# Feed-forward Strassen–Winograd products: new product order, with the T4 product merged into accumulator group A

A Trainium2 kernel in Tile, reviewed for correctness before it was run.

## The reference

~~~python
import math
import jax
import jax.numpy as jnp
from jax import lax
import numpy as np
D_MODEL = 1024
BATCH = 1
SEQ = 2048
DEPTH = 1
DEC_BATCH = 8
DEC_SEQ = 8
PAST_LEN = 16384
PAGE_SIZE = 128
MIX_WIDTH = D_MODEL
HGRN_WIDTH = MIX_WIDTH // 2
CONV_WIDTH = MIX_WIDTH - HGRN_WIDTH
HGRN_HEAD_DIM = 128
HGRN_HEADS = HGRN_WIDTH // HGRN_HEAD_DIM
CONV_K = 3
D_FF = 4 * D_MODEL
CHUNK = 64
PROJ_WIDTH = 4 * HGRN_WIDTH + 3 * CONV_WIDTH
SPLITS = (HGRN_WIDTH, 2 * HGRN_WIDTH, 3 * HGRN_WIDTH, 4 * HGRN_WIDTH,
          4 * HGRN_WIDTH + CONV_WIDTH, 4 * HGRN_WIDTH + 2 * CONV_WIDTH)
ALPHA = float((2 * DEPTH) ** 0.25)
BETA = float((8 * DEPTH) ** -0.25)
LN_EPS = 1e-5
RMS_EPS = 1e-6
kernel_name = "hgrn2_shortconv_hybrid_step"
def _layer_norm(x, g, b):
    xf = x.astype(jnp.float32)
    mu = jnp.mean(xf, axis=-1, keepdims=True)
    xc = xf - mu
    var = jnp.mean(xc * xc, axis=-1, keepdims=True)
    y = xc * lax.rsqrt(var + LN_EPS) * g.astype(jnp.float32) + b.astype(jnp.float32)
    return y.astype(x.dtype)
def _hgrn2(q, log_f, k, v, s0):
    bsz, t_len, n_h, d_k = q.shape
    d_v = v.shape[-1]
    c = math.gcd(t_len, CHUNK)
    n = t_len // c
    def to_chunks(a):
        return jnp.moveaxis(a.reshape(bsz, n, c, *a.shape[2:]), 1, 0)
    causal = jnp.tril(jnp.ones((c, c), dtype=bool))[None, :, :, None, None]
    def step(s_prev, inp):
        qc, lfc, kc, vc = inp
        b = jnp.cumsum(lfc, axis=1)
        o_inter = jnp.einsum('bthk,bhkv->bthv', qc * jnp.exp(b), s_prev)
        diff = b[:, :, None] - b[:, None, :]
        decay = jnp.exp(jnp.where(causal, diff, -jnp.inf))
        scores = jnp.einsum('bthk,btshk,bshk->bhts', qc, decay, kc)
        o_intra = jnp.einsum('bhts,bshv->bthv', scores, vc)
        b_last = b[:, -1]
        k_dec = kc * jnp.exp(b_last[:, None] - b)
        s_new = jnp.exp(b_last)[..., None] * s_prev + jnp.einsum('bshk,bshv->bhkv', k_dec, vc)
        return s_new, o_inter + o_intra
    s_fin, o = lax.scan(step, s0, (to_chunks(q), to_chunks(log_f), to_chunks(k), to_chunks(v)))
    o = jnp.moveaxis(o, 0, 1).reshape(bsz, t_len, n_h, d_v)
    return o, s_fin
def _layer(x, s_hgrn, conv_buf, lb, w_in, conv_w, onorm_g, w_out,
           ln1_g, ln1_b, w_ff1, w_ff2, ln2_g, ln2_b):
    bsz, t_len, _ = x.shape
    f32 = jnp.float32
    proj = jnp.einsum('btd,dp->btp', x, w_in)
    q, f_pre, i_val, g, gate_b, gate_c, h = jnp.split(proj, SPLITS, axis=-1)
    shp = (bsz, t_len, HGRN_HEADS, HGRN_HEAD_DIM)
    qh = jax.nn.silu(q.astype(f32)).reshape(shp)
    lbh = lb.reshape(HGRN_HEADS, HGRN_HEAD_DIM)
    log_f = jnp.logaddexp(jnp.log(lbh), jnp.log1p(-lbh) + jax.nn.log_sigmoid(f_pre.astype(f32).reshape(shp)))
    kh = -jnp.expm1(log_f)
    vh = i_val.astype(f32).reshape(shp)
    o, s_new = _hgrn2(qh, log_f, kh, vh, s_hgrn.astype(f32))
    o = o * lax.rsqrt(jnp.mean(o * o, axis=-1, keepdims=True) + RMS_EPS)
    o = o.reshape(bsz, t_len, HGRN_WIDTH) * onorm_g.astype(f32) * jax.nn.silu(g.astype(f32))
    u = gate_c * h
    full = jnp.concatenate([conv_buf.astype(u.dtype), u], axis=1)
    conv_out = sum(conv_w[j] * full[:, j:j + t_len] for j in range(CONV_K))
    yc = gate_b * conv_out
    new_buf = full[:, t_len:]
    mix = jnp.einsum('btm,md->btd', jnp.concatenate([o.astype(x.dtype), yc], axis=-1), w_out)
    x = _layer_norm(ALPHA * x + mix, ln1_g, ln1_b)
    hid = jnp.square(jax.nn.relu(jnp.einsum('btd,df->btf', x, w_ff1)))
    x = _layer_norm(ALPHA * x + jnp.einsum('btf,fd->btd', hid, w_ff2), ln2_g, ln2_b)
    return x, s_new, new_buf
def setup_inputs(seed: int = 0) -> dict:
    key = jax.random.key(seed)
    ks = jax.random.split(key, 16)
    nrm = jax.random.normal
    x_prompt = nrm(ks[0], (BATCH, SEQ, D_MODEL), jnp.float32)
    x_sample = nrm(ks[1], (DEC_BATCH, DEC_SEQ, D_MODEL), jnp.float32)
    state_hgrn = 0.5 * nrm(ks[2], (DEPTH, DEC_BATCH, HGRN_HEADS, HGRN_HEAD_DIM, HGRN_HEAD_DIM), jnp.float32)
    state_conv = 0.5 * nrm(ks[3], (DEPTH, DEC_BATCH, CONV_K - 1, CONV_WIDTH), jnp.float32)
    col_scale = jnp.concatenate([
        jnp.ones((2 * HGRN_WIDTH,), jnp.float32), jnp.full((HGRN_WIDTH,), BETA, jnp.float32),
        jnp.ones((HGRN_WIDTH + 2 * CONV_WIDTH,), jnp.float32), jnp.full((CONV_WIDTH,), BETA, jnp.float32)])
    w_in = nrm(ks[4], (DEPTH, D_MODEL, PROJ_WIDTH), jnp.float32) * (D_MODEL ** -0.5) * col_scale
    lb_logits = nrm(ks[5], (DEPTH, HGRN_WIDTH), jnp.float32)
    conv_w = nrm(ks[6], (DEPTH, CONV_K, CONV_WIDTH), jnp.float32) * (CONV_K ** -0.5)
    onorm_g = 1.0 + 0.01 * nrm(ks[7], (DEPTH, HGRN_WIDTH), jnp.float32)
    w_out = nrm(ks[8], (DEPTH, MIX_WIDTH, D_MODEL), jnp.float32) * (MIX_WIDTH ** -0.5) * BETA
    ln1_g = 1.0 + 0.01 * nrm(ks[9], (DEPTH, D_MODEL), jnp.float32)
    ln1_b = 0.01 * nrm(ks[10], (DEPTH, D_MODEL), jnp.float32)
    w_ff1 = nrm(ks[11], (DEPTH, D_MODEL, D_FF), jnp.float32) * (D_MODEL ** -0.5) * BETA
    w_ff2 = nrm(ks[12], (DEPTH, D_FF, D_MODEL), jnp.float32) * (D_FF ** -0.5) * BETA
    ln2_g = 1.0 + 0.01 * nrm(ks[13], (DEPTH, D_MODEL), jnp.float32)
    ln2_b = 0.01 * nrm(ks[14], (DEPTH, D_MODEL), jnp.float32)
    return {"x_prompt": x_prompt, "x_sample": x_sample,
            "state_hgrn": state_hgrn, "state_conv": state_conv,
            "w_in": w_in, "lb_logits": lb_logits, "conv_w": conv_w, "onorm_g": onorm_g,
            "w_out": w_out, "ln1_g": ln1_g, "ln1_b": ln1_b,
            "w_ff1": w_ff1, "w_ff2": w_ff2, "ln2_g": ln2_g, "ln2_b": ln2_b}
def reference(x_prompt, x_sample, state_hgrn, state_conv, w_in, lb_logits, conv_w, onorm_g,
              w_out, ln1_g, ln1_b, w_ff1, w_ff2, ln2_g, ln2_b):
    p = jax.nn.softmax(lb_logits.astype(jnp.float32), axis=0)
    cum = jnp.cumsum(p, axis=0)
    lower_bounds = cum - cum[0:1]
    yp, ys = x_prompt, x_sample
    hp_list, cp_list, hs_list, cs_list = [], [], [], []
    for l in range(DEPTH):
        weights = (w_in[l], conv_w[l], onorm_g[l], w_out[l], ln1_g[l], ln1_b[l],
                   w_ff1[l], w_ff2[l], ln2_g[l], ln2_b[l])
        s0 = jnp.zeros((BATCH, HGRN_HEADS, HGRN_HEAD_DIM, HGRN_HEAD_DIM), jnp.float32)
        b0 = jnp.zeros((BATCH, CONV_K - 1, CONV_WIDTH), x_prompt.dtype)
        yp, hp, cp = _layer(yp, s0, b0, lower_bounds[l], *weights)
        ys, hs, cs = _layer(ys, state_hgrn[l], state_conv[l], lower_bounds[l], *weights)
        hp_list.append(hp.astype(x_prompt.dtype))
        cp_list.append(cp.astype(x_prompt.dtype))
        hs_list.append(hs.astype(state_hgrn.dtype))
        cs_list.append(cs.astype(state_conv.dtype))
    new_hgrn_prompt = jnp.stack(hp_list, axis=0)
    new_conv_prompt = jnp.stack(cp_list, axis=0)
    new_hgrn_sample = jnp.stack(hs_list, axis=0)
    new_conv_sample = jnp.stack(cs_list, axis=0)
    return (yp, ys, new_hgrn_prompt, new_conv_prompt, new_hgrn_sample, new_conv_sample)
_first_inputs = setup_inputs
def setup_inputs(seed=0):
    import zlib
    import numpy as np
    out = dict(_first_inputs(seed))
    spreads = {}
    factors = {}
    for name, (base, spread) in spreads.items():
        noise = np.random.default_rng([zlib.crc32(name.encode()), seed]).standard_normal(out[name].shape)
        drawn = base * np.exp(spread * noise) if base else spread * noise
        out[name] = jnp.asarray(drawn.astype(out[name].dtype))
    for name, factor in factors.items():
        out[name] = (out[name] * factor).astype(out[name].dtype)
    return out
_narrow_inputs = setup_inputs
def setup_inputs(seed=0):
    out = dict(_narrow_inputs(seed))
    wider = {'onorm_g': 12.0, 'ln1_g': 6.37, 'ln1_b': 6.49, 'ln2_g': 6.17, 'ln2_b': 6.46}
    for name, times in wider.items():
        mean = out[name].mean()
        out[name] = (mean + times * (out[name] - mean)).astype(out[name].dtype)
    return out
_drawn_inputs = setup_inputs
def setup_inputs(seed=0):
    import zlib
    import numpy as np
    out = dict(_drawn_inputs(seed))
    spreads = {}
    factors = {}
    for name, (base, spread) in spreads.items():
        noise = np.random.default_rng([zlib.crc32(name.encode()), seed]).standard_normal(out[name].shape)
        drawn = base * np.exp(spread * noise) if base else spread * noise
        out[name] = jnp.asarray(drawn.astype(out[name].dtype))
    for name, factor in factors.items():
        out[name] = (out[name] * factor).astype(out[name].dtype)
    return out
~~~

## The kernel before

This version passed the check below.

Parts that the change does not touch are left out, as marked.

~~~python
from contextlib import ExitStack
from itertools import chain
import numpy as np
import concourse.bass as bass
import concourse.tile as tile
from concourse import mybir
from concourse._compat import with_exitstack
F32 = mybir.dt.float32
F32R = mybir.dt.float32r
U8 = mybir.dt.uint8
AF = mybir.ActivationFunctionType
ALU = mybir.AluOpType
AX = mybir.AxisListType
P = 128
D = 1024
KT = D // P
SEQ = 2048
TB = 512
NB = SEQ // TB
NC = TB // P
NS = 64
SB = 1
NH = 4
NF = 32
FC = 4
ALPHA = float(2.0 ** 0.25)
LN_EPS = 1e-5
RMS_EPS = 1e-6
SLOT = TB + NS
NSLOT = 29
NCH = NF // FC
RAW = {"B11": 0, "B21": 1, "B12": 2, "B22": 3}
SUMS = ("T1", "T2", "T3", "T4")
PRODUCTS = (("T4", "D"), ("B11", "A"), ("B21", "C"), ("T2", "A"), ("T1", "B"), ("T3", "A"), ("B22", "B"))
SLOT_OF = {"B21": 3, "B11": 1, "T4": 2, "T2": 2, "T1": 1, "B22": 3, "T3": 0}
INTO = {"C": {"B21": ((2, 0, 1),)}, "D": {"T4": ((0, 0, 1),)},
        "A": {"B11": ((2, 0, 1),), "T2": ((2, 1, -1),), "T3": ((0, 1, -1), (0, 0, 1))},
        "B": {"T1": ((0, 1, -1),), "B22": ((2, 1, -1),)}}
SAMPLE = {"B21": (1, ((0, 1),)), "B11": (0, ((0, 1), (1, -1))), "T1": (0, ((1, 1),)), "B22": (1, ((1, 1),))}
X_PLACES = (("T4", 6), ("B11", 6), ("B21", 6), ("T3", 6), ("B22", 5))
QUARTER = {"B11": (0, 0), "B21": (1, 0), "B12": (0, 1), "B22": (1, 1)}
NPLAIN = 2
NPART = 4
SUMMED = {"T2": ("T4", 2, 0, 2), "T1": ("B11", 1, 2, 1), "B22": ("B21", 3, 2, 3)}
M_ORDER = (4, 5, 6, 7, 0, 1, 2, 3)
@with_exitstack
def hybrid_step(ctx, tc, a, o):
    nc = tc.nc
    v, s, g, te = nc.vector, nc.scalar, nc.gpsimd, nc.tensor
    cst = ctx.enter_context(tc.tile_pool(name="cst", bufs=1))
    pool = ctx.enter_context(tc.tile_pool(name="pool", bufs=1))
    scratch = ctx.enter_context(tc.tile_pool(name="scratch", bufs=1, space=bass.MemoryType.DRAM))
    psum = ctx.enter_context(tc.tile_pool(name="psum", bufs=8, space=bass.MemoryType.PSUM))
    count = [0]
    def new(shape, tag, bufs, dt=F32, of=None):
        count[0] += 1
        return (of or pool).tile(list(shape), dt, tag=tag, bufs=bufs, name=f"{tag}{count[0]}")
    phase = {}
    def enter(name):
        if phase:
            phase["pool"].__exit__(None, None, None)
        phase["in"] = name[0]
        phase["pool"] = tc.tile_pool(name=name, bufs=1, reuse_waits="tile")
        phase["of"] = phase["pool"].__enter__()
    def S(shape=(P, SLOT), dt=F32):
        assert phase["in"] == "m"
        return new(shape, "S", NSLOT, dt, phase["of"])
    def TMP():
        return S((P, 4, P)) if phase["in"] == "m" else new((P, 4, P), "tmp", 2, F32, phase["of"])
    def TOK(dt=F32):
        return new((P, D), "tok", 8, dt)
    def X():
        return [[new((P, 4, SLOT), "X", 4, F32R) for _ in range(2)] for _ in range(2)]
    def SM(shape):
        return new(shape, "sm", 16)
    def SQ(shape):
        return new(shape, "sq", 10, F32, phase["of"])
    def PS(shape=(P, 512)):
        count[0] += 1
        return psum.tile(list(shape), F32, tag="ps", bufs=8, name=f"ps{count[0]}")
    ident = cst.tile([P, P], F32, name="ident")
    masks = cst.tile([P, 7, NC * 64], U8, name="masks")
    ones = cst.tile([P, P], F32R, name="ones")
    smask = cst.tile([NS, 8], F32, name="smask")
    small = cst.tile([P, 36], F32, name="small")
    lnb = cst.tile([P, 2, D], F32, name="lnb")
    nhalf = cst.tile([P, NH], F32, name="nhalf")
    tick = cst.tile([P, 1], F32, name="tick")
    halo = cst.tile([P, 4, 2], F32, name="halo")
    lw = cst.tile([P, 6, NH], F32, name="lw")
    lbl, onorm, convw = small[:, 0:4], small[:, 4:8], small[:, 8:20]
    lngt, lnbt = small[:, 20:28], small[:, 28:36]
    lb, omlb = lw[:, 4, :], lw[:, 5, :]
    enter("m0")
    mask_f = S((P, 7, 64))
    def load_constants():
        nc.sync.dma_start(small, a["small"])
        nc.sync.dma_start(ident, a["ident"])
        nc.sync.dma_start(mask_f, a["masks"])
        nc.sync.dma_start(smask, a["smask"])
        g.memset(nhalf, -0.5)
        g.memset(halo, 0.0)
        g.memset(ones.bitcast(F32), 1.0)
    def constants():
        v.tensor_reduce(lw[:, 0, :], lbl.unsqueeze(2), axis=AX.X, op=ALU.max)
        v.tensor_tensor(lw[:, 1, :], lbl, lw[:, 0, :], ALU.subtract)
        s.activation(lw[:, 2, :], lw[:, 1, :], AF.Exp)
        v.tensor_reduce(lw[:, 3, :], lw[:, 2, :].unsqueeze(2), axis=AX.X, op=ALU.add)
        v.reciprocal(lw[:, 0, :], lw[:, 3, :])
        v.tensor_tensor(lw[:, 1, :], lw[:, 2, :], lw[:, 0, :], ALU.mult)
        v.tensor_tensor(lb, lw[:, 1, :], lw[:, 1, :], ALU.subtract)
        v.tensor_scalar(omlb, lb, -1.0, 1.0, ALU.mult, ALU.add)
        v.tensor_copy(masks.rearrange("p l (c t) -> p l c t", c=NC),
                      mask_f.unsqueeze(2).to_broadcast([P, 7, NC, 64]))
    later = []
    def flush():
        for _ in range(len(later)):
            later.pop(0)()
    def flush_all():
        while later:
            flush()
    def split(hi, lo, src):
        s.activation(hi, src, AF.Copy)
        later.append(lambda: v.tensor_tensor(lo, src, hi.bitcast(F32), ALU.subtract))
    units, handles, stages = [], {}, {}
    at = {"dma": 0, "split": 0}
    def add_unit(src, scale=None, cols=D, use=None, spare=False):
        units.append((src, scale, cols, use, spare))
        return len(units) - 1
    def unit_dma():
        src, _, cols, _, _ = units[at["dma"]]
        st = TOK() if at["dma"] < 6 else new((P, D), "st", 3)
        if at["dma"] < 2:
            for half in (slice(0, D // 2), slice(D // 2, D)):
                (nc.scalar if at["dma"] else nc.sync).dma_start(st[:, half], src[:, half])
        else:
            nc.sync.dma_start(st.rearrange("p (q x) -> p q x", q=2) if len(src.shape) == 3 else st[:, :cols], src)
        stages[at["dma"]] = st
        at["dma"] += 1
    def unit_split():
        i = at["split"]
        at["split"] += 1
        _, scale, _, use, spare = units[i]
        st = stages.pop(i)
        if use is not None:
            use(st)
            return
        wh = new((P, D), "wh", 4, F32R)
        if i == 0:
# ... lines 150 to 159 left out
        def low():
            wl = TOK(F32R) if spare else new((P, D), "wl", 4, F32R)
            if scale is None:
                v.tensor_tensor(wl, st, wh.bitcast(F32), ALU.subtract)
            else:
                v.scalar_tensor_tensor(wl, st, scale, wh.bitcast(F32), ALU.mult, ALU.subtract)
            handles[i] = (wh, wl)
        later.append(low)
    def ahead(i):
        flush()
# ... lines 170 to 211 left out
    def layer_norm2(z, n, dst):
# ... lines 213 to 215 left out
        def a2():
            v.scalar_tensor_tensor(z[:n], z[:n], st[0][:n, 12:13], lnb[:n, 0, :], ALU.subtract, ALU.mult)
        def a3():
            v.scalar_tensor_tensor(z[:n], z[:n], st[0][:n, 15:16], lnb[:n, 1, :], ALU.mult, ALU.add)
# ... lines 220 to 224 left out
    def x_units(b):
# ... lines 226 to 236 left out
        def use_s(st):
# ... lines 238 to 241 left out
            for i in range(2):
                hi, lo = (x[i][:, :, TB:TB + NS] for x in xt[b])
                split(hi, lo, src[:, 4 * i:4 * i + 4, :])
        return [(a["xt"][b, u], D, lambda st, u=u: use(st, u)) for u in range(4)] + ([(a["xst"], KT * NS, use_s)] if b == SB else [])
    def w_in(i):
        return add_unit(a["w_in"][i])
    sums1 = [{k: scratch.tile([P, 2, D // 2], F32, tag=f"{k}_a{c}", bufs=1, name=f"{k}_a{c}") for k in SUMS}
             for c in range(NCH)]
    sums = [{k: scratch.tile([P, D], F32, tag=f"{k}_b{c}", bufs=1, name=f"{k}_b{c}") for k in SUMS} for c in range(NCH)]
# ... lines 251 to 258 left out
    def make_sums(at, cs):
        for to, of, acc in (("T1", "B11", False), ("T3", "B22", False), ("T1", "B12", True), ("T3", "B12", True),
                            ("T2", "T3", False), ("T2", "B11", True), ("T4", "T2", False), ("T4", "B21", True)):
            for c in cs:
                if acc:
# ... lines 264 to 271 left out
    for b in range(NB):
# ... lines 273 to 287 left out
        for part in range(NCH // NPART):
            ff1, ff2 = [], []
            cs = range(part * NPART, (part + 1) * NPART)
            for c in cs:
                if b == 0 and NPLAIN <= c < NPART:
                    ff1 += [(f, c, add_unit(a["w_ff1"][f])) for f in range(c * FC, c * FC + FC)]
                elif c >= NPLAIN:
                    ff1 += [(step, c, add_unit(quarter1(c, step))) for step, _ in PRODUCTS]
            if b == NB - 1:
                cs = [c for c in cs if c < NCH - 1]
            for step, _ in PRODUCTS:
                for c in cs:
                    ff2.append((step, c, add_unit(quarter2(c, step))))
                    if (step, c) in X_PLACES and nx:
                        src, cols, use = nx.pop(0)
                        add_unit(src, cols=cols, use=use)
# ... lines 304 to 312 left out
    for b in range(NB):
        pl = plan[b]
        samp = b == SB
        ncols = TB + (NS if samp else 0)
        segs = [(0, 512)] if not samp else [(0, 256), (256, 320)]
        nt = NC + (1 if samp else 0)
        tsz = [P] * NC + ([NS] if samp else [])
        tcol = [c * P for c in range(nt)]
        if b > 0:
# ... lines 322 to 332 left out
        tot7 = SM((P, NH, NC))
        tot3 = SM((P, NH, 8)) if samp else None
        sscs, skds = {}, {}
        vg = {}
# ... lines 337 to 348 left out
        def m1():
            for i in range(8):
                h, isf = i // 2, i % 2
                banks = yield from ptile(pl["m1"][i])
                if not isf:
# ... lines 354 to 356 left out
                    def silu(h=h, q=q, sg=sg, banks=banks):
                        for (c0, n), ps in zip(segs, banks):
                            v.tensor_tensor(q[:, c0:c0 + n], ps[:, :n], sg[:, c0:c0 + n], ALU.mult)
                        qs[h] = q
                    later.append(silu)
                else:
                    sp, sn = S(), S()
# ... lines 364 to 369 left out
                    fs[h], ks[h] = sp, sn
                    later.append(lambda h=h: ready.append(h))
                yield
        def m2():
            for part in range(2):
# ... lines 375 to 388 left out
                for t in range(nt):
# ... lines 390 to 393 left out
                    if t == NC:
                        up = upper(banks[t])
                        def gate_s(z=z, up=up, ps=banks[t], part=part):
# ... lines 397 to 402 left out
                            gates.append(True)
                        later.append(gate_s)
                    elif part == 0:
                        s.activation(vg[t][:n, 0:512], banks[t][:n, :], AF.Copy)
                    else:
                        s.activation(vg[t][:n, 512:1024], banks[t][:n, :], AF.Sigmoid)
                        def gate(z=vg[t][:n, 512:1024], ps=banks[t][:n, :]):
                            v.tensor_tensor(z, ps, z, ALU.mult)
                            gates.append(True)
                        later.append(gate)
            xpair.clear()
        ych, ycl = [], []
        ycp = S((P, 4, P), F32R) if samp else None
        def m3():
            for ct in range(4):
# ... lines 418 to 438 left out
                def taps(t=t, u=u, us=us, w0=w0, w1=w1, w2=w2, ct=ct):
                    v.scalar_tensor_tensor(t[:, 0:TB], u[:, 1:1 + TB], w1, t[:, 0:TB], ALU.mult, ALU.add)
                    v.scalar_tensor_tensor(t[:, 0:TB], u[:, 2:2 + TB], w2, t[:, 0:TB], ALU.mult, ALU.add)
                    if samp:
                        ts_ = t[:, TB:TB + NS].rearrange("p (b t) -> p b t", t=8)
                        v.tensor_scalar(ts_, us[:, :, 0:8], w0, None, ALU.mult)
                        v.scalar_tensor_tensor(ts_, us[:, :, 1:9], w1, ts_, ALU.mult, ALU.add)
                        v.scalar_tensor_tensor(ts_, us[:, :, 2:10], w2, ts_, ALU.mult, ALU.add)
                        nc.gpsimd.dma_start(o["cs"][ct], us[:, :, 8:10])
                later.append(taps)
                yield
                banks = yield from ptile(pl["m3"][ct][2])
# ... lines 451 to 453 left out
                split(hi[:, :TB], lo[:, :TB], t[:, :TB])
                if samp:
                    split(ycp[:, ct, 0:NS], ycp[:, ct, NS:P], t[:, TB:ncols])
                ych.append(hi)
# ... lines 458 to 461 left out
        def head(h):
# ... lines 463 to 467 left out
            sch = sc.rearrange("p c t -> p (c t)")
            if samp:
                ssc = SQ((P, NS))
                sscs[h] = ssc
# ... lines 472 to 475 left out
            def sample_scores(lev):
                if not samp or lev > 2:
                    return
                ps = PS()
# ... lines 480 to 483 left out
                L = 1 << lev
# ... lines 485 to 491 left out
            def decay(lev):
                nonlocal cur, off, end
                L = 1 << lev
# ... lines 495 to 506 left out
                cur, off = tt, noff
                if samp and lev == 2:
                    v.tensor_copy(tot3[:, h, :], tt[:, noff + TB // 8:noff + TB // 8 + 8])
            class Sums:
# ... lines 511 to 519 left out
                def low(self):
                    self.lo = S((P, self.n), F32R)
                    v.tensor_tensor(self.lo, self.p, self.hi.bitcast(F32), ALU.subtract)
                def sums(self):
                    ps = PS()
# ... lines 525 to 553 left out
            for lev in range(2, 7):
                ps = PS((P, NC, P))
                L = 1 << lev
# ... lines 557 to 577 left out
            kds[h] = kd
            if samp:
                ps2 = PS()
                te.transpose(ps2[:NS, :P], k[:, TB:TB + NS], ident)
# ... lines 582 to 585 left out
        def out_stages(c, pso, n):
            ms = SM((P, 12))
            og = S((P, NH, P))
            for h in range(NH):
                s.activation(og[:n, h, :], pso[:n, h, :], AF.Square, scale=float(P ** -0.5),
                             accum_out=ms[:n, h:h + 1])
            yield
# ... lines 593 to 610 left out
        def chunks():
# ... lines 612 to 636 left out
            c = 0
            smp = sample() if samp else None
            while c < NC or live or smp:
                for gen in list(live):
                    if next(gen, 0) == 0:
                        live.remove(gen)
                if c < NC:
# ... lines 644 to 654 left out
                    c += 1
                elif smp:
                    r = next(smp, 0)
                    if r == 0:
                        smp = None
                    elif r is not None:
                        gen = out_stages(NC, r, NS)
                        next(gen)
# ... lines 663 to 702 left out
        def recur():
            live, nxt = [], 0
            while live or nxt < NH:
                if nxt < NH and nxt in ready:
                    live.append(head(nxt))
                    nxt += 1
# ... lines 709 to 726 left out
        for i, _ in enumerate(main()):
            rec_step()
            if b == 0 and i >= 6:
                if i == 6:
                    hold(ks[0][:, 0:1])
                next(making, 0)
                next(making, 0)
            if b == 1 and i % 2 == 0:
                next(making1, 0)
            if i >= 16 and i % (3 if samp else 4) == 0:
                rec_step()
            if i % 2 == 0:
# ... lines 739 to 747 left out
        def norm_steps(tl):
# ... lines 749 to 770 left out
                v.tensor_tensor(tmp[:, :, :n], tmp[:, :, :n], bt, ALU.add)
            def part(t, i):
                hi, lo = (x[i][:, :, tcol[t]:tcol[t] + tsz[t]] for x in x1g)
                split(hi, lo, tmps.pop((t, i))[:, :, :tsz[t]])
            at_ = 2
            for i, t in enumerate(tl):
                steps[i][0].append(lambda t=t: stats(t))
                steps[i + 1][0].append(lambda t=t: scale(t))
                for k in range(2):
                    steps[at_][1].append(lambda t=t, k=k: flip(t, k))
                    steps[at_ + 1][0].append(lambda t=t, k=k: part(t, k))
                    at_ += 1 if tsz[t] == P else k
            return steps
        lnq = []
        def before():
            if lnq:
                for f in lnq[0][0]:
                    f()
        def after():
            if lnq:
                fs = lnq.pop(0)[1]
                if fs:
                    flush()
                for f in fs:
                    f()
        def drain():
            while lnq:
                before()
                after()
                flush()
        def affine(t, dh):
            z = x1[t][:tsz[t], dh * 512:dh * 512 + 512]
            for i, op in enumerate((ALU.mult, ALU.add)):
                v.tensor_tensor(z, z, lnb[:tsz[t], i, dh * 512:dh * 512 + 512], op)
        def add_sum(z, bank, t, scaled):
            up = upper(bank) if t == NC else None
            if scaled:
                v.scalar_tensor_tensor(z, z, ALPHA, bank[:tsz[t], :], ALU.mult, ALU.add)
            else:
                v.tensor_tensor(z, z, bank[:tsz[t], :], ALU.add)
            if up is not None:
                v.tensor_tensor(z, z, up, ALU.add)
        held = []
        def twice(passes, i):
            us = passes[i]
            if i == 1:
                yield held.pop()
                ahead(us[min(2, len(us) - 1)][1] + 1)
                yield held.pop()
            for j, (x, u) in enumerate(us):
                w = weights(u, 1 if i == 0 and j == len(us) - 1 else 0)
                if i == 0 and j >= len(us) - 2:
                    held.append((x, w))
                yield x, w
        for ps_i, tl in enumerate(pl["tiles"]):
            for t in tl:
                n = tsz[t]
                x1[t] = TOK()
                src = a["x"][b * TB + t * P:b * TB + t * P + n, :] if t < NC else a["xs"]
                nc.sync.dma_start(x1[t][:n, :], src)
            banks = {(t, dh): PS() for t in tl for dh in range(2)}
            for i, (m, (wh, wl)) in enumerate(twice(pl["m4"], ps_i)):
                before()
                if m < 4:
                    while not all(t in cath for t in tl):
                        rec_step()
                    flush()
                for t in tl:
                    cs = slice(tcol[t], tcol[t] + P)
                    for dh in range(2):
                        ds_ = slice(dh * 512, dh * 512 + 512)
                        if t == NC:
                            mm_pair(banks[t, dh], cath[t][:, m, :] if m < 4 else ycp[:, m - 4, :],
                                    wh[:, ds_], wl[:, ds_], i == 0, i == 7)
                        else:
                            lh, ll = ((cath[t][:, m, :], catl[t][:, m, :]) if m < 4
                                      else (ych[m - 4][:, cs], ycl[m - 4][:, cs]))
                            mm3(banks[t, dh], lh, ll, wh[:, ds_], wl[:, ds_], i == 0, i == 7)
                rec_step()
                after()
            for t in tl:
                n = tsz[t]
                for dh in range(2):
                    ds_ = slice(dh * 512, dh * 512 + 512)
                    add_sum(x1[t][:n, ds_], banks[t, dh], t, True)
            drain()
            lnq += norm_steps(tl)
        cath, catl, ych, ycl = {}, {}, [], []
        flush_all()
        enter(f"f{b}")
        raw, hid, written = {}, {}, [0] * NCH
        def F(shape, tag, bufs, dt=F32):
            return new(shape, tag, bufs, dt, phase["of"])
        rs = {}
        def sample_values(c, f):
            part = c // NPART
            if part not in rs:
                rs[part] = TOK().rearrange("p (f t) -> p f t", t=NS)
            return rs[part][:, f % (NPART * FC):f % (NPART * FC) + 2, :]
        def values(c):
            if c not in raw:
                raw[c] = F((P, 4, 2, 256), "raw", NPART)
            return raw[c]
        def chunk_done(c):
            r = raw[c]
            later.append(lambda: v.tensor_tensor(r[:, 0], r[:, 1], r[:, 0], ALU.subtract))
        def ff1(f, w, sg):
            wh, wl = w
            before()
            c, odd, q = f // FC, f % FC // 2, f % 2
            r = values(c)[:, 2 * odd:2 * odd + 2, q, :]
            banks = [PS() for _ in sg]
            for k in range(KT):
                for (c0, n), ps in zip(sg, banks):
                    mm3(ps[:, :n], wh[:, k * P:(k + 1) * P], wl[:, k * P:(k + 1) * P],
                        x1h[k][:, c0:c0 + n], x1l[k][:, c0:c0 + n], k == 0, k == KT - 1)
            for (c0, n), ps in zip(sg, banks):
                m = min(c0 + n, TB) - c0
                z = r[:, c0 // 256:(c0 + m) // 256]
                s.activation(z, ps[:, :m].rearrange("p (s t) -> p s t", t=256), AF.Relu)
                s.activation(z, z, AF.Square)
                if n > m:
                    z = sample_values(c, f - q)[:, q, :]
                    s.activation(z, ps[:, m:n], AF.Relu)
                    s.activation(z, z, AF.Square)
                written[c] += n
            if written[c] == 4 * ncols:
                chunk_done(c)
            after()
        xq = {"B21": [x[1][:, :, 256:] for x in x1g], "B11": [x[0][:, :, 256:] for x in x1g],
              "T4": [x[1][:, :, 0:256] for x in x1g]}
        def sum_steps():
            (h0, h1), (l0, l1) = ([x[:, :, 0:256] for x in y] for y in x1g)
            sa = F((P, 2, 4, 256), "raw", NPART)
            s1, s2 = sa[:, 0], sa[:, 1]
            r1, r2 = xr[0][:, 0], xr[0][:, 1]
            def parts(key, src, wide, half, tiles):
                xq[key] = tiles
                split(*(x[:, :, 0:256] for x in tiles), src)
                if wide and samp:
                    for x, y in zip(tiles, x1g):
                        s.activation(x[:, :, 256:], y[half][:, :, TB:TB + NS].bitcast(F32), AF.Copy)
            def wide():
                return [F((P, 4, 256 + NS), "sw", 4, F32R) for _ in range(2)]
            v.tensor_tensor(s1, h1, h0, ALU.subtract)
            yield
            v.tensor_tensor(s1, s1, l1, ALU.add)
            v.tensor_tensor(s1, s1, l0, ALU.subtract)
            yield
            v.scalar_tensor_tensor(s2, s1, -1.0, r1, ALU.mult, ALU.subtract)
            parts("T2", s2, False, 0, [TOK(F32R).rearrange("p (k t) -> p k t", k=4) for _ in range(2)])
            yield
            parts("T1", s1, True, 0, wide())
            v.tensor_tensor(r1, r1, h0, ALU.subtract)
            yield
            v.tensor_tensor(r1, r1, l0, ALU.subtract)
            parts("T3", r1, False, 0, [F((P, 4, 256), "sn", 2, F32R) for _ in range(2)])
            yield
            v.scalar_tensor_tensor(r2, r2, -1.0, s2, ALU.mult, ALU.subtract)
            parts("B22", r2, True, 1, wide())
            xr.clear()
            yield
        def relu2(z):
            s.activation(z, z, AF.Relu)
            s.activation(z, z, AF.Square)
        fb = {}
        def ff1_product(step, c, w):
            wh, wl = w
            before()
            r = values(c)
            k = to[step]
            if k not in fb:
                if samp and k != "D":
                    fb[k] = [PS()[:, :256 + NS] for _ in range(2)]
                else:
                    ps = PS((P, 2, 256))
                    fb[k] = [ps[:, q, :] for q in range(2)] + [ps]
                first = True
            else:
                first = False
            banks_ = fb[k]
            xh_, xl_ = xq[step]
            n = 256 + NS if samp and step in SAMPLE else 256
            for kk in range(4):
                for q in range(2):
                    cs = slice(q * 512 + kk * P, q * 512 + kk * P + P)
                    mm3_on(banks_[q][:, :n], wh[:, cs], wl[:, cs], xh_[:, kk, :n], xl_[:, kk, :n],
                           first and kk == 0 and (q == 0 or len(banks_) == 2), kk == 3)
            def out(slot, op):
                pairs_ = [(r[:, slot], banks_[2])] if len(banks_) == 3 else [(r[:, slot, q], banks_[q][:, :256]) for q in range(2)]
                for z, ps in pairs_:
                    if op < 2:
                        s.activation(z, ps, AF.Copy, scale=(1.0, -1.0)[op])
                    else:
                        v.tensor_tensor(z, z, ps, (ALU.add, ALU.subtract)[op - 2])
            def sout(half, op):
                if samp:
                    z = sample_values(c, c * FC + 2 * half)
                    for q in range(2):
                        ps = banks_[q][:, 256:]
                        if op < 2:
                            s.activation(z[:, q, :], ps, AF.Copy, scale=(1.0, -1.0)[op])
                        else:
                            v.tensor_tensor(z[:, q, :], z[:, q, :], ps, ALU.add)
                    if op == 2:
                        later.append(lambda: relu2(z))
            if step == "T4":
                out(0, 0)
            elif step == "B11":
                out(1, 0)
                sout(0, 0)
                sout(1, 1)
            elif step == "B21":
                out(1, 2)
                sout(0, 2)
                later.append(lambda: relu2(r[:, 1]))
            elif step == "T2":
                out(3, 1)
            elif step == "T1":
                out(2, 1)
            elif step == "T3":
                out(2, 3)
                out(0, 2)
                later.append(lambda: relu2(r.rearrange("p (a b) q t -> p a b q t", b=2)[:, :, 0]))
            else:
                out(3, 3)
                sout(1, 2)
                later.append(lambda: relu2(r[:, 3]))
                fb.clear()
                if b < NB - 1 or c < NCH - 1:
                    later.append(lambda: chunk_done(c))
            after()
        to = dict(PRODUCTS)
        for f, w in twice(pl["f0"], 0):
            ff1(f, w, [(0, 256)])
        drain()
        flush()
        making_sums = sum_steps()
        for _ in range(6):
            lnq += [([lambda: next(making_sums, 0)], [])]
        for f, w in twice(pl["f0"], 1):
            ff1(f, w, [(256, ncols - 256)])
        drain()
        for t, dh in ((2, 0), (3, 0), (0, 0), (1, 0), (2, 1), (3, 1), (0, 1), (1, 1), (4, 0), (4, 1)):
            if t < nt:
                lnq += [([lambda t=t, dh=dh: affine(t, dh)], [])]
                if b and len(lnq) % 3 == 2:
                    lnq.append(([], []))
        queue = []
        def prepare():
            if not queue:
                return
            step, c = queue.pop(0)
            r = raw[c]
            x = r[:, SLOT_OF[step]]
            h, l = F((P, 2, 256), "h", 3, F32R), F((P, 2, 256), "l", 3, F32R)
            split(h, l, x)
            hid[step, c] = (h, l)
            if step in SUMMED:
                assert (step, c) in summed
            seen.add((step, c))
            if step == PRODUCTS[-1][0]:
                del raw[c]
        summed, seen, sumq = set(), set(), []
        def sum_rows():
            k, c = sumq.pop(0)
            need, to_, of, less = SUMMED[k]
            assert (need, c) in seen
            summed.add((k, c))
            r = raw[c]
            later.append(lambda: v.scalar_tensor_tensor(r[:, to_], r[:, of], -1.0, r[:, less], ALU.mult, ALU.subtract))
        touched = set()
        def add_to(t, dh, bank, sign):
            z = x1[t][:, dh * 512:dh * 512 + 512]
            op = ALU.add if sign > 0 else ALU.subtract
            if (t, dh) in touched:
                v.tensor_tensor(z, z, bank, op)
            else:
                touched.add((t, dh))
                v.scalar_tensor_tensor(z, z, ALPHA, bank, ALU.mult, op)
        slow = []
        def sample_sums(bank, into):
            up = upper(bank)
            v.tensor_tensor(up, up, bank[:NS, :], ALU.add)
            def add(dh, sign):
                z = x1[NC][:NS, dh * 512:dh * 512 + 512]
                op = ALU.add if sign > 0 else ALU.subtract
                if (NC, dh) in touched:
                    v.tensor_tensor(z, z, up, op)
                else:
                    touched.add((NC, dh))
                    v.scalar_tensor_tensor(z, z, ALPHA, up, ALU.mult, op)
            for dh, sign in into:
                slow.append(lambda dh=dh, sign=sign: add(dh, sign))
        for part, (ff1_units, ff2_units) in enumerate(pl["parts"]):
            queue += [(step, c) for step, c, _ in ff2_units]
            for i, (step, c, u) in enumerate(ff1_units):
                if part == 1 and i in (4, 12):
                    norm_weights(1, (i // 8,))
                if len(ff1_units) - 5 <= i < len(ff1_units) - 3:
                    prepare()
                if b == 0 and part == 0:
                    if i == 0:
                        for _ in making:
                            pass
                    ff1(step, weights(u), segs)
                    hold(values(c)[:, 0, 0, 0:1])
                    next(making1, 0)
                    next(making1, 0)
                else:
                    ff1_product(step, c, weights(u))
                    if b == 0 and i < 8:
                        hold(values(c)[:, 0, 0, 0:1])
                        next(making1, 0)
            drain()
            if part == 1:
                xq.clear()
            sumq += [(k, c) for k in SUMMED for c in sorted({c for _, c, _ in ff2_units})]
            nsum = 0
            spairs = []
            squeue = [c * FC + 2 * SAMPLE[step][0] for step, c, _ in ff2_units if samp and step in SAMPLE]
            def sample_rows():
                if squeue:
                    f = squeue.pop(0)
                    hp = F((P, 2, P), "hp", 2, F32R)
                    split(hp[:, :, 0:NS], hp[:, :, NS:P], sample_values(f // FC, f))
                    spairs.append(hp)
            banks = {}
            sample_rows()
            cfirst, clast = ff2_units[0][1], ff2_units[-1][1]
            for n_, (step, c, u) in enumerate(ff2_units):
                w = weights(u)
                for _ in range(2 if len(slow) > 4 else 1):
                    if slow:
                        later.append(slow.pop(0))
                while sumq and (nsum * 3 + 6) // 2 <= n_:
                    sum_rows()
                    nsum += 1
                parts = [tuple(x[:, q * 512:q * 512 + 512] for x in w) for q in range(2)]
                prepare()
                if step in SAMPLE:
                    sample_rows()
                if pl["last"] and step == PRODUCTS[-1][0] and c >= NCH - 3:
                    if c == NCH - 3:
                        last = [F((P, 4, 2, 256), "raw", NPART, F32R) for _ in range(2)]
# ... lines 1116 to 1121 left out
                h, l = hid.pop((step, c))
                if b == 0 and n_ % 3 == 0:
                    hold(h[:, 0, 0:1].bitcast(F32))
                    next(making1, 0)
                for p in range(2):
                    cs = slice(p * P, p * P + P)
                    for q, (rh, rl) in enumerate(parts):
                        mm3_on(banks[k][p], h[:, q, cs], l[:, q, cs], rh, rl, first and q == 0, c == clast and q == 1)
                if samp and step in SAMPLE:
                    if c == cfirst:
                        ys = PS()
                    hp = spairs.pop(0)
                    for q, (rh, rl) in enumerate(parts):
                        mm_pair(ys, hp[:, q, :], rh, rl, c == cfirst and q == 0, c == clast and q == 1)
                if c == clast:
                    for t0, dh, sign in INTO[k][step]:
                        for p in range(2):
                            slow.append(lambda z=(t0 + p, dh, banks[k][p], sign): add_to(*z))
                    if samp and step in SAMPLE:
                        sample_sums(ys, SAMPLE[step][1])
            flush_all()
# ... lines 1143 to 1146 left out
        if b == NB - 1:
# ... lines 1148 to 1181 left out
            s.activation(lo, lo, AF.Identity, scale=st[:, 15:16], bias=st[:, 16:17])
            v.scalar_tensor_tensor(hi, hi, st[:, 12:13], lnb[:, 0, 512:], ALU.subtract, ALU.mult)
            v.scalar_tensor_tensor(hi, hi, st[:, 15:16], lnb[:, 1, 512:], ALU.mult, ALU.add)
            nc.sync.dma_start(dst(t)[:, 512:], hi)
# ... lines 1186 to 1192 left out
def _masks():
    m = np.zeros((P, 7, 64), np.float32)
    for lev in range(5):
        L = 1 << lev
# ... lines 1197 to 1240 left out
_OUTS = {"y": (SEQ, D), "ys": (NS, D), "hp": (NH, P, P), "cp": (P, 4, 2), "hs": (8, NH, P, P), "cs": (4, P, 8, 2)}
def kernel(**inputs):
# ... lines 1243 to 1246 left out
    a = {k: nc.dram_tensor(f"in_{k}", x.shape, mybir.dt.from_np(x.dtype), kind="ExternalInput").ap()
         for k, x in arrays.items()}
    o = {k: nc.dram_tensor(f"out_{k}", sh, F32, kind="ExternalOutput").ap() for k, sh in _OUTS.items()}
# ... lines 1250 to 1263 left out
~~~

## The change

The two feed-forward matmuls use seven quarter products per chunk instead of eight. The change moves the T4 product to the end and accumulates it on top of B11, T2 and T3 in group A. This removes the separate group D, its PSUM bank and one elementwise add, so the first-half quarter of FF1 can leave PSUM directly through Relu. The hidden-value slots and in-place row sums of FF2 are reassigned so that slot 2 stays intact until T4 reads it.

~~~diff
--- before.py
+++ after.py
@@ -30,19 +30,18 @@
 NSLOT = 29
 NCH = NF // FC
 RAW = {"B11": 0, "B21": 1, "B12": 2, "B22": 3}
 SUMS = ("T1", "T2", "T3", "T4")
-PRODUCTS = (("T4", "D"), ("B11", "A"), ("B21", "C"), ("T2", "A"), ("T1", "B"), ("T3", "A"), ("B22", "B"))
-SLOT_OF = {"B21": 3, "B11": 1, "T4": 2, "T2": 2, "T1": 1, "B22": 3, "T3": 0}
-INTO = {"C": {"B21": ((2, 0, 1),)}, "D": {"T4": ((0, 0, 1),)},
-        "A": {"B11": ((2, 0, 1),), "T2": ((2, 1, -1),), "T3": ((0, 1, -1), (0, 0, 1))},
-        "B": {"T1": ((0, 1, -1),), "B22": ((2, 1, -1),)}}
+PRODUCTS = (("B11", "A"), ("B21", "C"), ("T2", "A"), ("T1", "B"), ("T3", "A"), ("B22", "B"), ("T4", "A"))
+SLOT_OF = {"B21": 3, "B11": 1, "T4": 2, "T2": 1, "T1": 0, "B22": 3, "T3": 1}
+INTO = {"C": {"B21": ((2, 0, 1),)}, "B": {"T1": ((0, 1, -1),), "B22": ((2, 1, -1),)},
+        "A": {"B11": ((2, 0, 1),), "T2": ((2, 1, -1),), "T3": ((0, 1, -1),), "T4": ((0, 0, 1),)}}
 SAMPLE = {"B21": (1, ((0, 1),)), "B11": (0, ((0, 1), (1, -1))), "T1": (0, ((1, 1),)), "B22": (1, ((1, 1),))}
-X_PLACES = (("T4", 6), ("B11", 6), ("B21", 6), ("T3", 6), ("B22", 5))
+X_PLACES = (("B11", 6), ("B21", 6), ("T1", 6), ("B22", 6), ("T4", 5))
 QUARTER = {"B11": (0, 0), "B21": (1, 0), "B12": (0, 1), "B22": (1, 1)}
 NPLAIN = 2
 NPART = 4
-SUMMED = {"T2": ("T4", 2, 0, 2), "T1": ("B11", 1, 2, 1), "B22": ("B21", 3, 2, 3)}
+SUMMED = {"T2": ("B11", 1, 0, 1), "T3": ("T2", 1, 1, 2), "B22": ("B21", 3, 1, 3)}
 M_ORDER = (4, 5, 6, 7, 0, 1, 2, 3)
 @with_exitstack
 def hybrid_step(ctx, tc, a, o):
     nc = tc.nc
@@ -872,9 +871,9 @@
                 raw[c] = F((P, 4, 2, 256), "raw", NPART)
             return raw[c]
         def chunk_done(c):
             r = raw[c]
-            later.append(lambda: v.tensor_tensor(r[:, 0], r[:, 1], r[:, 0], ALU.subtract))
+            later.append(lambda: v.tensor_tensor(r[:, 0], r[:, 2], r[:, 0], ALU.subtract))
         def ff1(f, w, sg):
             wh, wl = w
             before()
             c, odd, q = f // FC, f % FC // 2, f % 2
@@ -939,9 +938,9 @@
             before()
             r = values(c)
             k = to[step]
             if k not in fb:
-                if samp and k != "D":
+                if samp:
                     fb[k] = [PS()[:, :256 + NS] for _ in range(2)]
                 else:
                     ps = PS((P, 2, 256))
                     fb[k] = [ps[:, q, :] for q in range(2)] + [ps]
@@ -958,9 +957,11 @@
                            first and kk == 0 and (q == 0 or len(banks_) == 2), kk == 3)
             def out(slot, op):
                 pairs_ = [(r[:, slot], banks_[2])] if len(banks_) == 3 else [(r[:, slot, q], banks_[q][:, :256]) for q in range(2)]
                 for z, ps in pairs_:
-                    if op < 2:
+                    if op == 4:
+                        s.activation(z, ps, AF.Relu)
+                    elif op < 2:
                         s.activation(z, ps, AF.Copy, scale=(1.0, -1.0)[op])
                     else:
                         v.tensor_tensor(z, z, ps, (ALU.add, ALU.subtract)[op - 2])
             def sout(half, op):
@@ -973,11 +974,9 @@
                         else:
                             v.tensor_tensor(z[:, q, :], z[:, q, :], ps, ALU.add)
                     if op == 2:
                         later.append(lambda: relu2(z))
-            if step == "T4":
-                out(0, 0)
-            elif step == "B11":
+            if step == "B11":
                 out(1, 0)
                 sout(0, 0)
                 sout(1, 1)
             elif step == "B21":
@@ -989,14 +988,16 @@
             elif step == "T1":
                 out(2, 1)
             elif step == "T3":
                 out(2, 3)
-                out(0, 2)
-                later.append(lambda: relu2(r.rearrange("p (a b) q t -> p a b q t", b=2)[:, :, 0]))
-            else:
+                later.append(lambda: relu2(r[:, 2]))
+            elif step == "B22":
                 out(3, 3)
                 sout(1, 2)
                 later.append(lambda: relu2(r[:, 3]))
+            else:
+                out(0, 4)
+                s.activation(r[:, 0], r[:, 0], AF.Square)
                 fb.clear()
                 if b < NB - 1 or c < NCH - 1:
                     later.append(lambda: chunk_done(c))
             after()
~~~

## The check

The check is the build for the chip, then a run in the instruction-level simulator with its race detector on. The run must end, and the outputs must be finite and agree with the reference within bounds. The ways it can end:

A. it passes
B. a data race: two accesses to the same memory (SBUF, PSUM or DRAM) that nothing orders, a PSUM bank conflict among them
C. a semaphore race: a wait that different increments can meet, or an increment or clear that is not ordered with a wait and can change what the wait sees
D. deadlock or hang: instructions wait on each other for ever, whether the build finds the cycle, the simulator stops, or the run times out
E. NaN or inf turns up in an output or on the way
F. wrong values: finite, but they differ from the reference by more than the check allows
G. a read of memory that was never written or still holds another tile's data, or an access out of bounds
H. the build refuses the kernel: no space, an operand or instruction that the hardware rules do not allow, or a check of the builder such as low-precision accumulation
I. the chip stops the program with an error

## The review, before the run

**Layout.** Write A11, A21, A12, A22 for slots 0 to 3 of `values(c)`; the plain `ff1` index `2 * odd` plus token half fixes this. `sum_steps` gives the operands the scheme needs:
- T1 takes A12−A11.
- T2 takes S2 = A11−A12−A21.
- T3 takes S3 = A21−A11.
- B22 takes −S2−A22.

**FF1 product path.** Group A becomes B11+T2+T3+T4. Slot 2 subtracts A after T3, before T4 is added. `out(0, 4)` then puts Relu(A) in slot 0 and squares it. `chunk_done` is queued after the slot 2 `relu2`. The algebra is right, and Tile orders the mid-group PSUM reads against the next matmuls.

**Reads of slot 0 before its write (least trust).** In block 0, part 1, the loop runs `ff1_product(step, c, weights(u))`. For `i < 8` it then runs `hold(values(c)[:, 0, 0, 0:1])`.
- Before the change, i = 0 was T4, and `out(0, 0)` had written slot 0 by then.
- Now i = 0 is B11 of chunk 4, which writes only slot 1 through `out(1, 0)`.
- B21 writes slot 1, T2 slot 3, T1 slot 2, T3 slot 2 and B22 slot 3. Slot 0 is first written at i = 6.
- So the holds at i = 0 to 5 read an element that chunk 4 has not written. At i = 7, chunk 5 repeats this.

The body of `hold` is not shown. Its [P, 1] argument, the `.bitcast(F32)` at another call and the [P, 1] tile `tick` point to a real copy that paces the gpsimd DMAs.

The "raw" tag has four slots. Chunks 0 to 3 and the `sa` tile have already used them, so chunk 4 reuses an old slot. The bytes at slot 0 still belong to an earlier tile, and the simulator refuses such a read. This happens long before any output is compared. The part 0 holds are safe, because the first plain `ff1` call of a chunk writes `[:, 0, 0]`.

**FF2 row sums.** `sumq` follows dict order: T2 for all chunks, then T3, then B22. With four chunks the pacing `(nsum * 3 + 6) // 2` runs them at n_ = 3, 4, 6, 7, then 9, 10, 12, 13, then 15, 16, 18, 19.
- T2 makes slot 1 = −(A12−A11)−A21 = S2, which is right.
- T3 overwrites slot 1 with −S2−A12 = S3, which is right.
- B22 then computes −slot1−slot3 with slot 1 already S3. It gets −S3−A22 instead of −S2−A22.

The operand error is S2−S3 = 2·A11−A12−2·A21, multiplied by the B22 weights. It lands in tokens 256–511 of each block, columns 512–1023, and LN2 spreads it over the row. If the run reached the comparison, the values would be wrong. Putting B22 before T3 alone does not help: T3's first sum would move to n_ = 15, while `prepare` asserts it at n_ = 14.

**Checked and found safe.**
- `prepare` runs two units ahead. Every `summed` and `seen` assert holds for four chunks and for the last part's three chunks.
- T1 (slot 0) and T4 (slot 2) read unmodified slots.
- `slow` drains in time. A's adds after T3 are queued at n_ = 19 and popped at 20 and 21, and T4 starts at 24. B's adds after T1 are popped at 16 and 17, and B22 starts at 20.
- The `INTO` signs and the coverage of all four quarters are right, and the first touch scales by ALPHA.
- FF1 PSUM use falls from seven banks to six in the sample block. `fb.clear()` still follows the last product.
- `xq["T4"]` views stay alive until `xq.clear()`, which comes after the last T4 product.
- `X_PLACES` still has five places, and the first still falls at (first step, chunk 6).
- The sample path reads its own `sample_values` and is unaffected.

**Chances.** A 2%, B 3%, C 1%, D 2%, E 2%, F 23%, G 64%, H 2%, I 1%.

Forecast: G.

## The result

The version read memory that it had not written, or went out of bounds.

~~~text
RuntimeError: Attempt to read data for sbuf tensor raw614_3930 (id: 507) accessed memory that's potentially conflicting with
  - raw359_2363 (line 56, id: 286)
~~~

## The repair

A later version passed the same check. Against the failing version:

~~~diff
--- before.py
+++ after.py
@@ -34,19 +34,19 @@
 PRODUCTS = (("B11", "A"), ("B21", "C"), ("T2", "A"), ("T1", "B"), ("T3", "A"), ("B22", "B"), ("T4", "A"))
 SLOT_OF = {"B21": 3, "B11": 1, "T4": 2, "T2": 1, "T1": 0, "B22": 3, "T3": 1}
 INTO = {"C": {"B21": ((2, 0, 1),)}, "B": {"T1": ((0, 1, -1),), "B22": ((2, 1, -1),)},
         "A": {"B11": ((2, 0, 1),), "T2": ((2, 1, -1),), "T3": ((0, 1, -1),), "T4": ((0, 0, 1),)}}
 SAMPLE = {"B21": (1, ((0, 1),)), "B11": (0, ((0, 1), (1, -1))), "T1": (0, ((1, 1),)), "B22": (1, ((1, 1),))}
 X_PLACES = (("B11", 6), ("B21", 6), ("T1", 6), ("B22", 6), ("T4", 5))
 QUARTER = {"B11": (0, 0), "B21": (1, 0), "B12": (0, 1), "B22": (1, 1)}
 NPLAIN = 2
 NPART = 4
-SUMMED = {"T2": ("B11", 1, 0, 1), "T3": ("T2", 1, 1, 2), "B22": ("B21", 3, 1, 3)}
+SUMMED = {"T2": ("B11", 1, 0, 1), "B22": ("B21", 3, 1, 3), "T3": ("T2", 1, 1, 2)}
 M_ORDER = (4, 5, 6, 7, 0, 1, 2, 3)
 @with_exitstack
 def hybrid_step(ctx, tc, a, o):
     nc = tc.nc
     v, s, g, te = nc.vector, nc.scalar, nc.gpsimd, nc.tensor
     cst = ctx.enter_context(tc.tile_pool(name="cst", bufs=1))
     pool = ctx.enter_context(tc.tile_pool(name="pool", bufs=1))
     scratch = ctx.enter_context(tc.tile_pool(name="scratch", bufs=1, space=bass.MemoryType.DRAM))
     psum = ctx.enter_context(tc.tile_pool(name="psum", bufs=8, space=bass.MemoryType.PSUM))
@@ -1075,19 +1075,19 @@
                         for _ in making:
                             pass
                     ff1(step, weights(u), segs)
                     hold(values(c)[:, 0, 0, 0:1])
                     next(making1, 0)
                     next(making1, 0)
                 else:
                     ff1_product(step, c, weights(u))
                     if b == 0 and i < 8:
-                        hold(values(c)[:, 0, 0, 0:1])
+                        hold(values(c)[:, 1, 0, 0:1])
                         next(making1, 0)
             drain()
             if part == 1:
                 xq.clear()
             sumq += [(k, c) for k in SUMMED for c in sorted({c for _, c, _ in ff2_units})]
             nsum = 0
             spairs = []
             squeue = [c * FC + 2 * SAMPLE[step][0] for step, c, _ in ff2_units if samp and step in SAMPLE]
             def sample_rows():
@@ -1098,19 +1098,19 @@
                     spairs.append(hp)
             banks = {}
             sample_rows()
             cfirst, clast = ff2_units[0][1], ff2_units[-1][1]
             for n_, (step, c, u) in enumerate(ff2_units):
                 w = weights(u)
                 for _ in range(2 if len(slow) > 4 else 1):
                     if slow:
                         later.append(slow.pop(0))
-                while sumq and (nsum * 3 + 6) // 2 <= n_:
+                while sumq and nsum + 3 <= n_:
                     sum_rows()
                     nsum += 1
                 parts = [tuple(x[:, q * 512:q * 512 + 512] for x in w) for q in range(2)]
                 prepare()
                 if step in SAMPLE:
                     sample_rows()
                 if pl["last"] and step == PRODUCTS[-1][0] and c >= NCH - 3:
                     if c == NCH - 3:
                         last = [F((P, 4, 2, 256), "raw", NPART, F32R) for _ in range(2)]
~~~

## Which parts matter

Each of these was run through the same check:

- only the part of the repair at lines 43 to 43 (from `SUMMED = {"T2": ("B11", 1, 0, 1), "T3": ("T2", 1, 1, 2), "B22": ("B21"`) of the failing version: was refused by the build ("AssertionError:  /   line 1253, in kernel: hybrid_step(tc, a, o) /   line 1111, in hybrid_step: prepare()")
- only the part of the repair at lines 1084 to 1084 (from `hold(values(c)[:, 0, 0, 0:1])`) of the failing version: gave wrong values ("output 0 (1, 2048, 1024): relative error 1.982e-01 (under 2e-2 is asked for); farthest at (0, 1326, 722): -2.2236733436584473 for -0.22614383697509766 / output 1 (8, 8, 1024): relative error 3.133e-07 (under 2e-2 is asked for); farthest at (3, 2, 940): -3.3168225288391113 for -3.316824436187744 / output 2 (1, 1, 4, 128, 128): relative error 1.193e-06 (under 2e-2 is asked for); farthest at (0, 0, 2, 36, 15): -1.602654218673706 for -1.602648377418518")
- only the part of the repair at lines 1107 to 1107 (from `while sumq and (nsum * 3 + 6) // 2 <= n_:`) of the failing version: read memory that it had not written, or went out of bounds, as before
- the repair without its part at lines 43 to 43 (from `SUMMED = {"T2": ("B11", 1, 0, 1), "T3": ("T2", 1, 1, 2), "B22": ("B21"`) of the failing version: gave wrong values ("output 0 (1, 2048, 1024): relative error 1.982e-01 (under 2e-2 is asked for); farthest at (0, 1326, 722): -2.2236733436584473 for -0.22614383697509766 / output 1 (8, 8, 1024): relative error 3.133e-07 (under 2e-2 is asked for); farthest at (3, 2, 940): -3.3168225288391113 for -3.316824436187744 / output 2 (1, 1, 4, 128, 128): relative error 1.193e-06 (under 2e-2 is asked for); farthest at (0, 0, 2, 36, 15): -1.602654218673706 for -1.602648377418518")
- the repair without its part at lines 1084 to 1084 (from `hold(values(c)[:, 0, 0, 0:1])`) of the failing version: read memory that it had not written, or went out of bounds, as before
- the repair without its part at lines 1107 to 1107 (from `while sumq and (nsum * 3 + 6) // 2 <= n_:`) of the failing version: was refused by the build ("AssertionError:  /   line 1253, in kernel: hybrid_step(tc, a, o) /   line 1111, in hybrid_step: prepare()")

## Why

**The fault.** The change moves T4 from first to last in `PRODUCTS` and leaves `hold(values(c)[:, 0, 0, 0:1])` as it was. The call at fault sits in the `else` branch of the part loop, under `if b == 0 and i < 8:`. In block 0 only part 1 reaches the branch, because part 0 goes through plain `ff1`.

Part 1 starts at chunk 4 with seven products per chunk, so i = 0 to 6 is chunk 4 and i = 7 is chunk 5's first product. Before the change, i = 0 and i = 7 were T4, whose `out(0, 0)` wrote slot 0 before the hold read it.

After the change the slots written are:
- B11 and B21: slot 1
- T2: slot 3
- T1 and T3: slot 2
- B22: slot 3
- T4: slot 0, by `out(0, 4)`, at i = 6

The holds at i = 0 to 5 and at i = 7 therefore read slot 0 of a tile in which only other slots have been written. `values(c)` comes from the tag "raw" with `NPART` = 4 buffers, and the four buffers have already served chunks 0 to 3. The bytes there still belong to an earlier "raw" tile. The message names two tiles of that tag, `raw614_3930` as the one read and `raw359_2363` as the one it conflicts with.

**What removes it.** The new `hold(values(c)[:, 1, 0, 0:1])` removes the refusal. Slot 1 is written by B11's `out(1, 0)`, the first product of chunks 4 and 5, so each of the eight holds reads a written element. This cures the read and does not merely silence the check. The repair without this line fails as before, and this line alone lets the run reach the comparison.

**The second fault behind it.** With only that line, output 0 is off by 1.982e-01. `SUMMED` put T3 before B22. In a part of four chunks, T3's sum rewrites slot 1 from S2 to S3 at n_ = 9 and later. B22's sum, first at n_ = 15, then forms −S3−A22 instead of −S2−A22.

B22's product goes to `(2, 1, -1)`, which is tokens 256–511 of a block and columns 512–1023. The farthest element, (0, 1326, 722), is token 302 of its block and column 722. Outputs 1 and 2 are fine.

Reordering `SUMMED` to T2, B22, T3 cures this, but not alone. T3's first sum then comes at `nsum` = 8, due at (8·3+6)//2 = 15. `prepare` works two units ahead and reaches T3, unit 16, at n_ = 14. Its assertion `(step, c) in summed` fails, and the build's AssertionError names the `prepare()` call in that loop.

The new pacing `nsum + 3 <= n_` puts that sum at n_ = 11. The pacing line cures neither fault: alone it leaves the read as before, and adding it without the reorder gives the same wrong figures.

**Not settled.** The body of `hold` is left out, and nothing printed counts which chunk the two tile numbers belong to or which of the seven bad holds the simulator met first.

## On a chip

Nothing shown runs on a chip. By the code the bad hold would simply read an earlier tile's bytes, and whether that does harm depends on the body of `hold`, which is left out. The wrong B22 sum behind it is plain arithmetic in the code and would give wrong outputs on a chip too.

## The review in hindsight

The review forecast the right letter and the right line. The deciding step was listing, for the new order, which slot each product writes, and setting that against the unchanged reader: "Slot 0 is first written at i = 6." It then used the four-buffer "raw" tag to see that those bytes belonged to an earlier tile.

It also found the hidden second fault, "It gets −S3−A22 instead of −S2−A22", and placed it in the token and column range where the run with only the `hold` line repaired was farthest off. Its remark that "T3's first sum would move to n_ = 15, while `prepare` asserts it at n_ = 14" is what the build refused when the `SUMMED` order alone was repaired.

It inferred that `hold` really reads its argument from the other call sites, and the run bore that out. The runs shown reveal no real flaw.

## What to carry to other kernels

When the order of steps that fill parts of one buffer changes, list the first writer of each part again, and check every reader against it, including reads that serve only pacing. When values are rewritten in place, check that every consumer of the old value comes before the rewrite, and that any pacing formula still meets its deadline after a reorder. One refusal can hide a second fault: here the read stopped the run before the wrong sums could be compared.
